# A change to a kernel

A Trainium2 kernel in Tile for eight cores. Each change is traced through the code before it is run; then its result is given, and at the end why.

## The inputs

From the reference program:

~~~python
D_MODEL = 1024
BATCH = 1
SEQ = 512
DEPTH = 2
CONV_WIDTH = D_MODEL
CONV_K = 3
HEAD_DIM = 64
V_HEAD_DIM = 2 * HEAD_DIM
N_DIFF_HEADS = D_MODEL // V_HEAD_DIM
QK_WIDTH = N_DIFF_HEADS * 2 * HEAD_DIM
ATTN_WIDTH = N_DIFF_HEADS * V_HEAD_DIM
ROT_DIM = HEAD_DIM // 4
ROPE_THETA = 500000.0
Q_BLOCK = 128
D_FF = ((8 * D_MODEL // 3 + 255) // 256) * 256
NORM_EPS = 1e-6
N_BRANCHES = 2
IN_WIDTH = 3 * CONV_WIDTH + 2 * QK_WIDTH + ATTN_WIDTH + N_BRANCHES * D_MODEL
kernel_name = "hybrid_gated_conv_diffattn_macaron_encoder"
_drawn_inputs = setup_float32
def setup_float32(seed: int = 0) -> dict:
    key = jax.random.key(0)
    ks = jax.random.split(key, 14)
    nrm = jax.random.normal
    D = D_MODEL
    return {
        "x": nrm(ks[0], (BATCH, SEQ, D), jnp.float32),
        "w_in": nrm(ks[1], (DEPTH, D, IN_WIDTH), jnp.float32) * D ** -0.5,
        "b_gate": nrm(ks[2], (DEPTH, N_BRANCHES * D), jnp.float32) * 0.01,
        "conv_w": nrm(ks[3], (DEPTH, CONV_K, CONV_WIDTH), jnp.float32) * CONV_K ** -0.5,
        "w_conv_out": nrm(ks[4], (DEPTH, CONV_WIDTH, D), jnp.float32) * CONV_WIDTH ** -0.5,
        "w_attn_out": nrm(ks[5], (DEPTH, ATTN_WIDTH, D), jnp.float32) * ATTN_WIDTH ** -0.5,
        "lam_vec": nrm(ks[6], (DEPTH, 4, HEAD_DIM), jnp.float32) * 0.1,
        "subln_w": 1.0 + 0.02 * nrm(ks[7], (DEPTH, V_HEAD_DIM), jnp.float32),
        "w_o": nrm(ks[8], (DEPTH, D, D), jnp.float32) * D ** -0.5,
        "ffn1_w13": nrm(ks[9], (DEPTH, D, 2 * D_FF), jnp.float32) * D ** -0.5,
        "ffn1_w2": nrm(ks[10], (DEPTH, D_FF, D), jnp.float32) * D_FF ** -0.5,
        "ffn2_w13": nrm(ks[11], (DEPTH, D, 2 * D_FF), jnp.float32) * D ** -0.5,
        "ffn2_w2": nrm(ks[12], (DEPTH, D_FF, D), jnp.float32) * D_FF ** -0.5,
        "norm_w": 1.0 + 0.02 * nrm(ks[13], (DEPTH, 6, D), jnp.float32),
    }
def setup_float32(seed=0):
    import zlib
    import numpy as np
    out = dict(_drawn_inputs(seed))
    spreads = {}
    factors = {'b_gate': 8.0, 'subln_w': 3.994}
    for name, (base, spread) in spreads.items():
        noise = np.random.default_rng([zlib.crc32(name.encode()), seed]).standard_normal(out[name].shape)
        drawn = base * np.exp(spread * noise) if base else spread * noise
        out[name] = __import__('jax').numpy.asarray(drawn.astype(out[name].dtype))
    for name, factor in factors.items():
        out[name] = (out[name] * factor).astype(out[name].dtype)
    return out
def setup_inputs():
    return {k: jnp.asarray(v).astype(jnp.bfloat16) for k, v in setup_float32(0).items()}
~~~

## The kernel

This version passes the check below. Parts that the changes do not touch are left out, as marked.

~~~python
import math
import ml_dtypes
import numpy as np
import concourse.bass as bass
from concourse import mybir
from concourse.masks import make_identity
BF = mybir.dt.bfloat16
F32 = mybir.dt.float32
I32 = mybir.dt.int32
ALU = mybir.AluOpType
ACTF = mybir.ActivationFunctionType
AX = mybir.AxisListType
SEQ, D, DEPTH, NK = 512, 1024, 2, 8
DFF, FS = 2816, 352
FBLK = [(0, 128), (128, 128), (256, 96)]
EPS = 1e-6
GROUPS = [list(range(8))]
CLAMP = 43.0
def input_shard_spec():
    ax = ("core_a", "core_b", "hbm")
    return {
        "x": (None, ax, None),
        "conv_w": (None, None, ax),
    }
# ... lines 25 to 43 left out
    def __init__(self, count=1):
        self.count, self.t = count, 0.0
class Stream:
    def __init__(self, gen, prio, at):
        self.gen, self.prio, self.base, self.fin, self.req, self.done = gen, prio, at, at, None, Event()
class Order:
    LAT = 0.13
    def __init__(self, locks):
        self.free = {"pe": 0.0, "act": 0.0, "dve": 0.0, "pool": 0.0, "dma": 0.0}
        self.locks, self.streams, self.cur, self.now = dict(locks), [], None, 0.0
        self.hold = 0
    def spawn(self, gen, prio):
        st = Stream(gen, prio, self.cur.fin if self.cur else 0.0)
        self.streams.append(st)
        return st
    def release(self, lock, n=1):
        self.locks[lock] += n
    def signal(self, ev):
        ev.count -= 1
        ev.t = max(ev.t, self.cur.fin)
    def advance(self, st):
        self.cur = st
        try:
            st.req = next(st.gen)
            if st.req[0] == "op":
                _, eng, cost, dep, prio = st.req
                if dep:
                    st.base = st.fin
        except StopIteration:
            self.signal(st.done)
            self.streams.remove(st)
    def run(self):
        while self.streams:
            best = None
            moved = False
            for st in sorted(self.streams, key=lambda q: q.prio):
                if st.req is None:
# ... lines 81 to 84 left out
                if k == "t":
                    st.fin = max(st.fin, st.base) + st.req[1]
                elif k == "wait":
                    if st.req[1].count > 0:
                        continue
                    st.fin = max(st.fin, st.req[1].t + st.req[2])
                elif k == "clear":
                    if self.hold:
                        continue
                    st.fin = max(st.fin, self.now)
                elif k == "acq":
                    if self.locks[st.req[1]] < st.req[2] + (st.req[3] if len(st.req) > 3 else 0):
                        continue
                    self.locks[st.req[1]] -= st.req[2]
                    st.fin = max(st.fin, self.now)
                else:
                    start = max(st.base, self.free[st.req[1]])
                    pr = st.prio if st.req[4] is None else st.req[4]
                    if best is None or (start, pr) < best[0]:
                        best = ((start, pr), st)
                    continue
                st.req = None
                moved = True
                break
            if moved:
                continue
            assert best is not None, "streams wait for each other"
            (start, _), st = best
            _, eng, cost, _, _ = st.req
# ... lines 114 to 118 left out
def op(eng, cost, dep=True, prio=None):
    return ("op", eng, cost, dep, prio)
def kernel(tc, ins, outs):
    nc = tc.nc
    V, S, T, G, SY = nc.vector, nc.scalar, nc.tensor, nc.gpsimd, nc.sync
# ... lines 124 to 127 left out
    with es:
        cp = es.enter_context(tc.sbuf_pool(name="const", bufs=1))
        wp = es.enter_context(tc.sbuf_pool(name="weights", bufs=1))
        sp = es.enter_context(tc.sbuf_pool(name="work", bufs=2))
        hp = es.enter_context(tc.sbuf_pool(name="xch", bufs=1))
        pp = es.enter_context(tc.psum_pool(name="psum", bufs=1))
        S.preload_act_table_set("natural_log_exp_and_others")
        xin = cp.tile([128, 2, 256], BF, name="xin")
        for h, q in enumerate((SY, S)):
            q.dma_start(out=xin[:, h], in_=ins["x"][0, 32 * h:32 * h + 32, :].rearrange("t (g c) -> g t c", g=4))
        nrm = cp.tile([96, 128], BF, name="nrm")
        S.dma_start(out=nrm[:], in_=ins["norm_w"][:, :, :].rearrange("l i (c p) -> (l i c) p", p=128))
        ident_t = cp.tile([128, 128], BF, name="ident")
        make_identity(nc, ident_t[:])
        ident = ident_t[:]
        ones_t = cp.tile([128, 128], BF, name="ones")
        V.memset(ones_t[:], 1.0 / 1024)
        ones = ones_t[:]
        blk = cp.tile([128, 128], F32, name="blk")
        rows = cp.tile([128, 32], F32, name="rows")
        V.tensor_reduce(rows[:], ident.rearrange("p (g t) -> p t g", t=32), axis=AX.X, op=ALU.add)
        V.tensor_scalar(blk[:].rearrange("p (g t) -> p g t", t=32), rows[:].unsqueeze(1).to_broadcast([128, 4, 32]), 1.0 / 1024, None, op0=ALU.mult)
        vecs = cp.tile([12, 128], BF, name="vecs")
        pid = SY.partition_id()
        quad = T.partition_id() & 3
        lamv = cp.tile([128, DEPTH * 4 * 64], BF, name="lamv")
        wtm = cp.tile([128, 256], BF, name="wtm")
        tab = cp.tile([128, 128 + 2 * SEQ], BF, name="tab")
        perm, tabc, tabs = tab[:, 0:128], tab[:, 128:128 + SEQ], tab[:, 128 + SEQ:128 + 2 * SEQ]
        od = Order({"mm": 8, "z0": 2, "z1": 2, "qt": 3})
        past, pace = [], []
        def mm(*args, **kw):
            past.append((od.now, T.matmul(*args, **kw)))
        def load(dst, src, after=None):
            d = SY.dma_start(out=dst, in_=src)
            if after is not None:
                tc.add_manual_dep(d.ins, after.ins.name, mybir.DependencyInfo(mybir.DependencyClass.Sync, mybir.DependencyReason.DATA), reason="pace weight loads")
                return
            while len(past) > 1 and past[1][0] <= od.now - 1.2:
                past.pop(0)
            if past:
                tc.add_manual_dep(d.ins, past[0][1].ins.name, mybir.DependencyInfo(mybir.DependencyClass.Sync, mybir.DependencyReason.DATA), reason="pace weight loads")
        class Ffn:
            def __init__(self, nm, l):
                self.nm, self.l = nm, l
                self.w13, self.w13s, self.got2, self.used = [], [], Event(), Event(2)
                self.got13, self.got13s = ([[Event(), Event()] for _ in range(4)] for _ in range(2))
                self.quarter = not (nm == "ffn2" and l == DEPTH - 1)
            def load(self):
                src = ins[self.nm + "_w13"]
                first = self.l == 0 and self.nm == "ffn1"
                base = (pid & 4) * 96 + 2048
                if self.quarter:
                    self.w13 = [wp.tile([128, 2, 2, 256], BF, name="w13_%d" % kk, tag="w13_%d" % kk, bufs=2) for kk in range(4)]
                self.w13s = [wp.tile([128, 2, 2, 384], BF, name="w13s%d" % kk, tag="w13s%d" % kk, bufs=1) for kk in range(4)]
                for n in range(8 if self.quarter else 0):
                    kk, gu = (n % 4, n // 4) if first else (n // 2, n % 2)
                    if first and n == 5:
                        yield "wait", started[0], 0.0
                    if not first:
                        yield "clear",
                    yield op("dma", 0.42, False)
                    load(self.w13[kk][:, :, gu, :], src[self.l, kk * 256:(kk + 1) * 256, bass.ds(pid * 256 + gu * DFF, 256)].rearrange("(k p) n -> p k n", p=128), pace[0] if first and n >= 5 else None)
                    od.signal(self.got13[kk][gu])
                if first:
                    yield "wait", started[1], 0.0
                w = 384 if self.quarter else FS
                for n in range(8):
                    kk, gu = n // 2, n % 2
                    yield "clear",
                    yield op("dma", 0.62, False)
                    load(self.w13s[kk][:, :, gu, 0:w], src[self.l, kk * 256:(kk + 1) * 256, bass.ds((base if self.quarter else pid * FS) + gu * DFF, w)].rearrange("(k p) n -> p k n", p=128))
                    od.signal(self.got13s[kk][gu])
                self.w2 = wp.tile([128, 5, D], BF, name="w2", tag="w2", bufs=1)
                src = ins[self.nm + "_w2"]
                for b in range(5 if self.quarter else 3):
                    if self.quarter:
                        m, o = 128, (pid * 256 + 128 * b if b < 2 else base + 128 * (b - 2))
                    else:
                        m, o = FBLK[b][1], pid * FS + FBLK[b][0]
                    yield "clear",
                    yield op("dma", 0.8, False)
                    load(self.w2[0:m, b, :], src[self.l, bass.ds(o, m), :])
                od.signal(self.got2)
        class Zw:
            def __init__(self, l):
                self.l, self.w, self.got, self.used = l, {}, [Event() for _ in range(7)], Event(2)
            def load(self):
                for s in (3, 4, 5, 2, 1, 0, 6):
                    n = 256 if s == 6 else 128
                    self.w[s] = wp.tile([128, 8, n], BF, name="wz%d" % s, tag="wz%d" % s, bufs=1)
                    for a in range(2):
                        yield "clear",
                        yield op("dma", 0.78, False)
                        load(self.w[s][:, 4 * a:4 * a + 4, :], ins["w_in"][self.l, 512 * a:512 * a + 512, bass.ds(pid * n + s * D, n)].rearrange("(k p) n -> p k n", p=128))
                    od.signal(self.got[s])
        class Wo:
            def __init__(self, l):
                self.l, self.w, self.got, self.used = l, [], [Event() for _ in range(3)], Event(2)
            def load(self):
                for i, nm in enumerate(("w_conv_out", "w_attn_out", "w_o")):
                    w = wp.tile([128, 8, D], BF, name=nm, tag=nm, bufs=1)
                    for q in range(8):
                        yield "clear",
                        yield op("dma", 0.82, False)
                        load(w[:, q, :], ins[nm][self.l, q * 128:q * 128 + 128, :])
                    self.w.append(w)
                    od.signal(self.got[i])
        def loader():
            prev = {}
            for l in range(DEPTH):
                for key in ("f1", "z", "o", "f2"):
                    if key == "f2":
                        yield "wait", sts[l]["sent0"], 0.0
                    if l:
                        yield "wait", W[key, l - 1].used, 0.0
                        yield "wait", settled[l - 1], 0.0
                    yield from W[key, l].load()
        hT = [[hp.tile([128, 8, 4, 32], BF, name="hT%d%d" % (h, a)) for a in range(2)] for h in range(2)]
        rs = [[hp.tile([128, 8, 4, 32], BF, name="rs%d%d" % (h, a)) for a in range(2)] for h in range(2)]
        pkc = hp.tile([128, 8, 2, 32], BF, name="pkc")
        pkg = [hp.tile([128, 8, 2, 32], BF, name="pkg%d" % h) for h in range(2)]
        at = [hp.tile([128, 8, 32], BF, name="at%d" % h) for h in range(2)]
        fin = [hp.tile([128, 8, 256], BF, name="fin%d" % h) for h in range(2)]
# ... lines 252 to 254 left out
        slots = iter(cc.sems)
        def xchg(dst, src, cost, **pat):
            od.hold += 1
            yield op("dma", cost, True, 0)
            od.hold -= 1
            s = next(slots)
            inc = cc.remote_dma_broadcast_einops(dst, src, remote_sem=s, **pat)
            cc.wait_inc(s, inc, acquire=[dst])
            yield "t", 0.8
        def ps(tag, shape, dt=F32):
            return pp.tile(shape, dt, name="ps_" + tag, tag=tag, bufs=8)
        lam_init = [0.8 - 0.6 * math.exp(-0.3 * l) for l in range(DEPTH)]
        def late_constants():
            yield "t", 9.0
            yield op("dma", 0.2)
            SY.dma_start(out=vecs[0:6, :], in_=ins["conv_w"][:, :, :].rearrange("l k p -> (l k) p"))
            SY.dma_start(out=vecs[6:8, :], in_=ins["subln_w"][:, :])
            for l in range(DEPTH):
                SY.dma_start(out=vecs[8 + 2 * l:10 + 2 * l, :], in_=ins["b_gate"][l, bass.ds(pid * 256, 256)].rearrange("(g p) -> g p", p=128))
            V.tensor_scalar(cvh[:], cv[:], 0.5, None, op0=ALU.mult)
            yield op("dma", 0.9)
            SY.dma_start(out=tab[:], in_=table[:, :])
            for g in range(4):
                yield op("dma", 0.2)
                SY.dma_start(out=wtm[32 * g:32 * g + 32], in_=ins["norm_w"][DEPTH - 1, 5, 256 * g:256 * g + 256].partition_broadcast(32))
            yield op("dma", 0.4)
            SY.dma_start(out=lamv[:], in_=ins["lam_vec"][:, :, :].rearrange("l a d -> (l a d)").partition_broadcast(128))
            yield "t", 4.0
            yield "acq", "mm", 1
            yield op("pe", 0.15)
            pv = ps("mm", [128, 12], BF)
            T.transpose(pv[:], vecs[:], ident[0:12, 0:12])
# ... lines 287 to 290 left out
            lam_prod = cp.tile([128, DEPTH * 2, 64], F32, name="lam_prod")
# ... lines 292 to 294 left out
            lam_s = cp.tile([128, DEPTH * 2], F32, name="lam_s")
            yield op("dve", 0.3)
            V.tensor_reduce(lam_s[:], lam_prod[:], axis=AX.X, op=ALU.add)
            lam_e = cp.tile([128, DEPTH * 2], F32, name="lam_e")
# ... lines 299 to 302 left out
            V.tensor_tensor(neglam[:], lev[:, :, 1], lev[:, :, 0], op=ALU.subtract)
            for l in range(DEPTH):
                V.tensor_scalar(neglam[:, l:l + 1], neglam[:, l:l + 1], -lam_init[l], None, op0=ALU.add)
                V.tensor_scalar(subw[:, l:l + 1], cx[:, 6 + l:7 + l], 1.0 - lam_init[l], None, op0=ALU.mult)
            for l in range(DEPTH):
                for j in range(3):
                    yield op("dve", 0.2)
                    V.tensor_scalar(taps[:, l, j, :], ident, cx[:, 3 * l + j:3 * l + j + 1], None, op0=ALU.mult)
        def nw(l, i, half):
            t = cvh if half else cv
            b = (l * 6 + i) * 8
            return t[:, b:b + 8].unsqueeze(2).to_broadcast([128, 8, 32])
        def rstd_of(sq, h, keep=None):
            v = sp.tile([128, 32], F32, name="rstd", tag="rstd%d" % h)
            yield "acq", "mm", 1
            yield op("pe", 0.21)
            p = ps("mm", [128, 32])
            for k in range(8):
# ... lines 321 to 323 left out
            S.activation(v[:], v[:], ACTF.Exp, bias=k_zero, scale=-0.5)
            if keep is not None:
                od.spawn(kept(keep, p), 3)
            else:
                od.release("mm")
            return v
        def kept(keep, p):
            yield op("dve", 0.08)
            V.tensor_scalar(keep[:], p[:], EPS, None, op0=ALU.add)
            od.release("mm")
        def bc(y):
            return y[:].unsqueeze(1).to_broadcast([128, 8, 32])
        def ht(tag, h, shape, dt):
            return sp.tile(shape, dt, name=tag, tag="%s%d" % (tag, h), bufs=1)
        class Mean:
            def __init__(self, h, n, weighted=True):
                self.h, self.n, self.i, self.p = h, n, 0, None
                self.ss = sp.tile([128, 2], F32, name="ss", tag="ss%d" % h)
                self.fw = ht("fw", h, [128, 256], F32) if weighted else None
            def add(self, f, width):
                i, self.i = self.i, self.i + 1
                junk = ht("sq", self.h, [128, 256], BF)
                yield op("act", 0.17 + 0.0008 * width)
                S.activation(junk[:, 0:width], f, ACTF.Square, accum_out=self.ss[:, i:i + 1])
            def sum(self, i):
                if i == 0:
                    yield "acq", "mm", 1
                    self.p = ps("mm", [128, 1])
                yield op("pe", 0.25)
                T.matmul(self.p[:], blk[:], self.ss[:, i:i + 1], start=(i == 0), stop=(i == self.n - 1))
            def rstd(self, bias):
                yield op("act", 0.4)
                v = sp.tile([128, 1], F32, name="rstd", tag="rstd%d" % self.h)
                S.activation(v[:], self.p[:], ACTF.Ln, bias=k_eps, scale=1.0)
                od.release("mm")
                S.activation(v[:], v[:], ACTF.Exp, bias=bias, scale=-0.5)
                return v
        def first_norm(h):
            m = Mean(h, 1, False)
            yield from m.add(xin[:, h], 256)
            od.hold += 1
# ... lines 365 to 369 left out
            yield "acq", "mm", 1
            yield op("pe", 0.22)
            pt = ps("mm", [128, 2, 128], BF)
            for c in range(2):
# ... lines 374 to 383 left out
            od.release("mm")
            pace.append(d)
            got_h[h] = sent
            od.hold -= 1
        def rows_of_x(h):
# ... lines 389 to 393 left out
            yield "acq", "mm", 1, 3
            yield op("pe", 0.3)
            p = ps("mm", [128, 2, 128])
            for c in range(2):
                for j, part in enumerate((hi, lo)):
                    for g in range(4):
                        T.matmul(p[32 * g:32 * g + 32, c], part[:, 2 * g + c, :], ident, start=(c == 0 and j == 0), stop=(c == 1 and j == 1), tile_position=(0, 32 * g))
            yield op("act", 0.26)
            x_tm[h] = ht("gz", h, [128, 256], F32)
            S.copy(x_tm[h][:], p[:].rearrange("p c f -> p (c f)"))
            od.release("mm")
        def send(h, hs, a):
            return od.spawn(xchg(hT[h][a][:].rearrange("p r k t -> p r (k t)"), hs[:].rearrange("p k t -> p (k t)"), 0.75, repeat="R p f -> S p R f"), od.cur.prio + 0.01 * a).done
        def bc4(r):
            return r[:].unsqueeze(1).to_broadcast([128, 4, 32])
        def pre_norm(h, l, i, src=None, keep=False):
            yield op("act", 0.31)
            sq = ht("sq", h, [128, 8, 32], BF)
            src = xT[h][:] if src is None else src
            S.activation(sq[:], src, ACTF.Square)
            yield op("dve", 0.34, False)
            xw = ht("fw", h, [128, 8, 32], F32)
            V.tensor_tensor(xw[:], src, nw(l, i, False), op=ALU.mult)
            od.hold += 1
            r = yield from rstd_of(sq, h, msq[h] if keep else None)
# ... lines 419 to 425 left out
            od.hold -= 1
        def squares(h, l, i, half, cross=False):
            sq, fw = ht("sq", h, [128, 8, 32], BF), ht("fw", h, [128, 8, 32], F32)
            s2 = ht("s2", h, [128, 8, 2, 32], BF) if cross else None
            def part(f, ks):
                n = (ks.stop - ks.start) / 8
                yield op("act", 0.08 + 0.2 * n)
                S.activation(sq[:, ks], f, ACTF.Square)
                yield op("dve", 0.07 + 0.27 * n, False)
                V.tensor_tensor(fw[:, ks], f, nw(l, i, half)[:, ks], op=ALU.mult)
                if cross:
                    od.spawn(crossed(ks, n), od.cur.prio)
            def crossed(ks, n):
                yield op("dve", 0.07 + 0.27 * n)
                V.scalar_tensor_tensor(s2[:, ks, 0], fw[:, ks], 2.0, xT[h][:, ks], op0=ALU.mult, op1=ALU.mult)
                yield op("act", 0.08 + 0.2 * n, False)
                S.activation(s2[:, ks, 1], fw[:, ks], ACTF.Square)
                od.signal(ready)
            ready = Event(8)
            return sq, fw, (s2, ready), part
        def post_norm(h, sq, fw):
            r = yield from rstd_of(sq, h)
            yield op("dve", 0.8)
            V.tensor_tensor(fw[:], fw[:], bc(r), op=ALU.mult)
            V.tensor_tensor(xT[h][:], fw[:], xT[h][:], op=ALU.add)
        def junction(h, sq, fw, cross, l, i):
            s2, ready = cross
            od.hold += 1
            ln, sd, r1, rho, c = (sp.tile([128, 32], F32, name=n, tag="%s%d" % (n, h), bufs=1) for n in ("ln", "sd", "r1", "rho", "cc"))
            yield "acq", "mm", 1
            yield op("pe", 0.21)
            p = ps("mm", [128, 32])
            for k in range(8):
# ... lines 459 to 465 left out
            def bulk():
                for a, ks in enumerate((lo, hi)):
                    yield op("dve", 0.2)
                    V.tensor_tensor(Y[:, ks], xT[h][:, ks], bc4(sd), op=ALU.mult)
                    yield op("dve", 0.2)
                    V.tensor_tensor(Y[:, ks], Y[:, ks], fw[:, ks], op=ALU.add)
                    yield op("dve", 0.2)
                    V.tensor_tensor(Yw[:, ks], Y[:, ks], nw(l, i, False)[:, ks], op=ALU.mult)
                    od.signal(made[a])
            def small():
                yield "wait", ready, 0.0
                yield "acq", "mm", 1
                yield op("pe", 0.27)
                p2 = ps("mm", [128, 2, 32])
                for k in range(8):
# ... lines 481 to 497 left out
            scaled = Event()
            od.signal(scaled)
            e = od.spawn(small(), od.cur.prio - 0.01).done
            od.spawn(bulk(), od.cur.prio)
# ... lines 502 to 515 left out
        def warm(need, us, spare=3):
            yield "acq", "mm", 1, spare
            p = ps("mm", [128, 128])
            while begun[0] < need:
                yield op("pe", us, False, 50)
                if begun[0] < need:
                    T.matmul(p[:], idle[:], idle[:], start=True, stop=True)
            od.release("mm")
        def mvh(h, k):
            return hT[h][k // 4][:, :, k % 4, :]
        def as_rt(ap):
            return ap.rearrange("p (r t) -> p r t", t=32)
        def ffn(h, l, i, nxt, pr):
            wt = W["f1" if i == 1 else "f2", l]
            last = nxt is None
            if last:
                od.spawn(rows_of_x(h), 6)
            acts = [None] * 3
            def gate_act(p, b, m, n):
                yield "acq", "z%d" % h, 1
                g = sp.tile([128, 256], F32, name="g", tag="gu%d" % h)
                z = sp.tile([128, 256], F32, name="sgz", tag="sgz%d" % h)
# ... lines 538 to 546 left out
                yield op("act", 0.19 + 0.00082 * n)
                S.activation(z, z, ACTF.Exp, bias=k_zero[0:m], scale=-1.0)
                yield op("dve", 0.07 + 0.00105 * n)
                V.tensor_tensor(z, z, g, op=ALU.mult)
            def swiglu(p, b, m, n, gated):
                yield "wait", gated, 0.0
                yield op("dve", 0.07 + 0.00105 * n)
                acts[b] = ht("act%d_" % b, h, [128, 256], BF)
                V.tensor_tensor(acts[b][0:m, 0:n], zs[b][0:m, 0:n], p[0:m, :], op=ALU.mult)
                od.release("z%d" % h)
                od.release("mm")
            zs = [None] * 3
            gated, done = [None] * 3, [None] * 3
            for n, (b, gu) in enumerate(((0, 0), (0, 1), (1, 0), (1, 1), (2, 0), (2, 1))):
                part4 = wt.quarter and b == 2
                o, m = FBLK[b] if not wt.quarter else (128 * b, 128)
                nt = 192 if part4 else 256
                got, w13 = (wt.got13, wt.w13) if wt.quarter and b < 2 else (wt.got13s, wt.w13s)
                yield "acq", "mm", 1, 2
                p = ps("mm", [128, nt])
                for k in range(0, 8, 2):
                    yield "wait", got[k // 2][gu], 2.0
                    yield "wait", got_h[h][k // 4], 0.0
                    yield op("pe", 0.21 if part4 else 0.265, k == 0 and gu == 0, pr)
                    if h == 0 and n == 0 and k == 0:
                        begun[0] += 1
                    for kk in (k, k + 1):
                        if part4:
                            for j in range(3):
                                mm(as_rt(p[:, 64 * j:64 * j + 64]), w13[k // 2][:, kk % 2, gu, 128 * j:128 * j + 128], hT[h][k // 4][:, bass.ds(quad * 2, 2), kk % 4, :], start=(kk == 0 and j == 0), stop=(kk == 7 and j == 2))
                        else:
                            mm(as_rt(p[0:m, :]), w13[k // 2][:, kk % 2, gu, o:o + m], mvh(h, kk), start=(kk == 0), stop=(kk == 7))
                if gu == 0:
                    gated[b] = od.spawn(gate_act(p, b, m, nt), 2 + 0.02 * b).done
                else:
                    done[b] = od.spawn(swiglu(p, b, m, nt, gated[b]), 1.9 + 0.02 * b).done
            yield "wait", wt.got2, 2.0
            sb = [ht("sb%d_" % a, h, [128, 8, 4, 32], BF) for a in range(2)]
            w2 = wt.w2
            def part(p, j, bs, first):
                if last:
                    yield from rows_part(p, j, bs, first)
                    return
                for jj in range(2):
                    c = (2 * j + jj) * 128
                    yield op("pe", 0.132 * len(bs) if bs[0] == 0 else 0.1, first and jj == 0, pr)
                    for b in bs:
                        if b < 2:
                            mm(p[:, jj, :], w2[:, b, c:c + 128], acts[b][:], start=(b == 0 and jj == 0), stop=False)
                        else:
                            for s in range(3):
                                mm(p[:, jj, bass.ds(quad * 64, 64)], w2[:, 2 + s, c:c + 128], acts[2][:, 64 * s:64 * s + 64], start=False, stop=(s == 2 and jj == 1))
            def rows_part(p, j, bs, first):
                p, c = p[:].rearrange("p a (b f) -> p (a b) f", b=2), 128 * (j // 2)
                for s in range(4):
                    if s % 2 == 0:
                        yield op("pe", 0.132 * len(bs), first and s == 0, pr)
                    tok = 32 * (4 * (j % 2) + s)
                    for b in bs:
                        m = FBLK[b][1]
                        for g in range(4):
                            mm(p[32 * g:32 * g + 32, s], acts[b][0:m, tok:tok + 32], w2[0:m, b, 256 * g + c:256 * g + c + 128], start=(b == 0 and s == 0), stop=(b == 2 and s == 3), tile_position=(0, 32 * g))
            def evac(p, j):
                dst = sb[j // 2][:, :, 2 * (j % 2):2 * (j % 2) + 2, :].rearrange("p s j t -> p j s t")
                src = p[:].rearrange("p j (s t) -> p j s t", t=32)
                if last:
                    dst = sb[j // 2][:].rearrange("p s k t -> p s (k t)")[:, 4 * (j % 2):4 * (j % 2) + 4]
                    src = p[:].rearrange("p a (b f) -> p (a b) f", b=2)
                yield op("dve", 0.6) if j % 2 else op("act", 0.48)
                (V.tensor_copy if j % 2 else S.copy)(dst, src)
                od.release("mm")
            early, outs_ = [], []
            yield "wait", done[0], 0.0
            yield "wait", done[1], 0.0
            for j in range(4):
                yield "acq", "mm", 1, 2
                early.append(ps("mm", [128, 2, 256]))
                yield from part(early[j], j, (0, 1), j == 0)
            if h == 1:
                od.spawn(warm(3 * l + (2 if i == 1 else 4), 0.08, 1), 50)
            yield "wait", done[2], 0.3
            od.hold += 1
            for j in range(4):
                p = early[j]
                yield from part(p, j, (2,), j == 0)
                outs_.append(od.spawn(evac(p, j), 1).done)
            od.signal(wt.used)
            if last:
                mean, summed = Mean(h, 2), Event()
            else:
                sq, fw, cross, norm_part = squares(h, l, i, True)
            def rows_norm(a, f):
                cols = slice(128 * a, 128 * a + 128)
                yield from mean.add(f, 128)
                yield op("dve", 0.2, False)
                V.tensor_tensor(mean.fw[:, cols], f, wtm[:, cols], op=ALU.mult)
                if a:
                    od.release("mm")
                    yield "wait", summed, 0.0
                yield from mean.sum(a)
                od.signal(summed)
            def reduce_part(a):
                for e in outs_[2 * a:2 * a + 2]:
# ... lines 650 to 653 left out
                if a:
                    yield "acq", "mm", 1
                    yield op("pe", 0.53)
                    f = ps("mm", [128, 4, 32])
                    for r in range(8):
# ... lines 659 to 672 left out
            for e in [od.spawn(reduce_part(a), 0.01 * a + 0.1 * h).done for a in range(2)]:
                yield "wait", e, 0.0
            if not last:
                yield from post_norm(h, sq, fw)
                yield from pre_norm(h, *nxt, keep=h == 0 and nxt[1] == 2)
                return
            r = yield from mean.rstd(k_lnhalf)
# ... lines 680 to 685 left out
            def store(q):
                rows = slice(64 * q, 64 * q + 64)
                yield from xchg(fin[h][rows], fo[rows], 0.75, repeat="R p f -> S p R f")
                yield op("dma", 1.5)
                for j in (2 * q, 2 * q + 1):
                    (S if h and j % 2 else SY).dma_start(out=dst[h, j], in_=fin[h][32 * j:32 * j + 32, :, :])
            for q in range(2):
                od.spawn(store(q), 0.1 * q)
        def proj(h, wz, s, p, pr, first, cols=slice(0, 128)):
            yield "wait", wz.got[s], 2.0
            for k in range(8):
                if k % 2 == 0:
                    yield "wait", got_h[h][k // 4], 0.0
                    yield op("pe", 0.265, first and k == 0, pr)
                    if h == 0 and first and k == 0:
                        begun[0] += 1
                mm(as_rt(p), wz.w[s][:, k, cols], mvh(h, k), start=(k == 0), stop=(k == 7))
        def mixer(h, l, st, pr):
            wz, wo = W["z", l], W["o", l]
            hs = slice(h * 256, h * 256 + 256)
            def rotate(i, p, dst, ev):
# ... lines 707 to 710 left out
                V.scalar_tensor_tensor(c[:], p[:, 0, :], sc, tabc[:, hs], op0=ALU.mult, op1=ALU.mult)
                yield op("dve", 0.34, False)
                V.scalar_tensor_tensor(s[:], p[:, 0, :], sc, tabs[:, hs], op0=ALU.mult, op1=ALU.mult)
                yield op("pe", 0.27)
                mm(p[:, 1, :], ident, c[:], start=True, stop=False)
                mm(p[:, 1, :], perm, s[:], start=False, stop=True)
                yield op("act", 0.26)
                S.copy(dst, p[:, 1, :])
                od.release("mm")
                od.signal(ev)
            def value(p):
                yield op("act", 0.26)
# ... lines 723 to 725 left out
                yield "acq", "mm", 1
                yield op("pe", 0.15)
                pt = ps("mm", [128, 2, 128], BF)
                for i in range(2):
# ... lines 730 to 732 left out
                od.release("mm")
                od.signal(st["vd"])
            def conv_h(p, hc):
                yield op("dve", 0.33)
                V.tensor_copy(hc[:], p[:])
                od.release("mm")
            def conv_in(p, hc, hd):
                yield "wait", hd, 0.0
                yield op("dve", 0.34)
                V.tensor_tensor(st["u"][:, 1:513].rearrange("p (r h t) -> p h r t", h=2, t=32)[:, h], as_rt(p[:]), as_rt(hc[:]), op=ALU.mult)
                od.release("mm")
                od.signal(st["rest"])
            def conv_gate(p):
                yield op("act", 0.26)
                S.copy(st["bg"][:].rearrange("p (r h t) -> p h r t", h=2, t=32)[:, h], as_rt(p[:]))
                od.release("mm")
                od.signal(st["rest"])
            def gates(p):
                z = ht("gz", h, [128, 2, 256], F32)
# ... lines 752 to 762 left out
                yield from xchg(pkg[h][:].rearrange("p r g t -> p r (g t)"), st["pkg"][h][:].rearrange("p r g t -> p r (g t)"), 0.4, rearrange="R p S f -> S p R f")
                od.signal(st["gated"][h])
            a_done, hd = None, None
            hc = ht("hc", h, [128, 256], BF)
            for n, sec in enumerate(("kqvhcbg", "kvhcbqg")[h]):
                yield "acq", "mm", 1, 2
                p = ps("mm", [128, 2, 256] if sec in "kqg" else [128, 256])
                if sec == "g":
                    for g in range(2):
                        yield from proj(h, wz, 6, p[:, g, :], pr, False, slice(g * 128, g * 128 + 128))
                else:
                    yield from proj(h, wz, {"b": 0, "c": 1, "h": 2, "q": 3, "k": 4, "v": 5}[sec], p[:, 0, :] if sec in "kq" else p[:], pr, n == 0)
                if sec == "k":
                    od.spawn(rotate(1, p, st["k"][:, hs], st["kd"]), 1.0)
                elif sec == "q":
                    od.spawn(rotate(0, p, st["q"][h][:], st["q"][2 + h]), 1.2)
                elif sec == "v":
                    od.spawn(value(p), 1.2)
                elif sec == "h":
                    hd = od.spawn(conv_h(p, hc), 1.25).done
                elif sec == "c":
                    od.spawn(conv_in(p, hc, hd), 1.25)
                elif sec == "b":
                    od.spawn(conv_gate(p), 1.25)
                else:
                    od.spawn(gates(p), 1.4 + h)
                if n == 2:
                    a_done = od.spawn(attn_half(h, st, l), 1 + 0.2 * h).done
                    if h == 0:
                        od.spawn(conv(st, l), 1.3)
            od.signal(wz.used)
            yield "wait", a_done, 0.0
            yield "wait", wo.got[1], 2.0
# ... lines 796 to 798 left out
            def mixed(a, p):
                jj = slice(4 * a, 4 * a + 4)
                r2 = lambda ap: ap.rearrange("p (r g) t -> p r g t", g=2)
                yield "wait", st["gated"][h], 0.0
                yield op("dve", 0.2, True, 0.5)
                V.tensor_tensor(r2(t[:, jj]), r2(p[:]), pkg[h][:, 4 + 2 * a:6 + 2 * a], op=ALU.mult)
                od.release("mm")
                yield "wait", st["conv"][h], 0.0
                yield op("dve", 0.2, True, 0.5)
                V.tensor_tensor(y[:, jj], t[:, jj], st["yc"][:, jj, h], op=ALU.add)
            for j in range(8):
                if j % 4 == 0:
                    yield "acq", "mm", 1
                    p = ps("mm", [128, 4, 32])
                if j % 2 == 0:
                    yield op("pe", 0.43, j == 0, 0.5 + 0.1 * h)
                for k in range(8):
                    mm(p[:, j % 4], wo.w[1][:, k, j * 128:(j + 1) * 128], at[h][:, k, :], start=(k == 0), stop=(k == 7))
# ... lines 817 to 820 left out
            p2 = ps("mm", [128, 8, 32])
            for k in range(8):
                if k % 4 == 0:
                    yield "wait", ys[k // 4], 0.0
                if k % 2 == 0:
                    yield op("pe", 0.43, k % 4 == 0, 0.5 + 0.1 * h)
                for j in range(8):
                    mm(p2[:, j], wo.w[2][:, k, j * 128:(j + 1) * 128], y[:, k, :], start=(k == 0 and j == 0), stop=(k == 7 and j == 7))
            od.signal(wo.used)
            if h == 0:
                od.spawn(warm(3 * l + 3, 0.08), 50)
            sq, fw, cross, norm_part = squares(h, l, 3, False, h == 0)
            yield from norm_part(p2[:], slice(0, 8))
            od.release("mm")
# ... lines 835 to 840 left out
            for a in range(2):
                yield "wait", got_h[h][a], 0.0
            od.signal(settled[l])
        def conv(st, l):
            wo = W["o", l]
            yield "wait", st["rest"], 0.0
            yield "acq", "mm", 1
            yield op("pe", 0.8)
            p = ps("mm", [128, 512])
            for j in range(3):
# ... lines 851 to 858 left out
            p = ps("mm", [128, 8, 2, 32])
            for j in range(8):
                if j % 2 == 0:
                    yield op("pe", 0.53, j == 0)
                for k in range(8):
                    mm(p[:, j], wo.w[0][:, k, j * 128:(j + 1) * 128], pkc[:, k], start=(k == 0), stop=(k == 7))
            both = Event(2)
            def gate_conv(h):
                yield "wait", st["gated"][h], 0.0
                yield op("dve", 0.34)
                V.tensor_tensor(st["yc"][:, :, h].rearrange("p (r g) t -> p r g t", g=2), p[:, :, h].rearrange("p (r g) t -> p r g t", g=2), pkg[h][:, 0:4], op=ALU.mult)
                od.signal(st["conv"][h])
                both.count -= 1
                if both.count == 0:
                    od.release("mm")
            for h in range(2):
                od.spawn(gate_conv(h), 0.6 + 0.6 * h)
        def attn_qt(h, qt, st, l, ah):
            yield "acq", "qt", 1
            nm = sp.tile([128, 2], F32, name="nm", bufs=3)
            pb = sp.tile([128, 2, 512], BF, name="pb", bufs=3)
            a = sp.tile([128, 512], BF, name="a", bufs=3)
            aT = sp.tile([128, 4, 128], BF, name="aT", bufs=3)
            r = sp.tile([128, 1], F32, name="r", bufs=3)
            ep = sp.tile([128, 1], F32, name="ep", bufs=3)
            junk = sp.tile([128, 128], BF, name="junk", bufs=3)
            def softmax(c):
                yield "acq", "mm", 1
                yield op("pe", 0.27)
                s = ps("mm", [128, 512])
                mm(s[:], st["q"][h][64 * c:64 * c + 64, qt * 128:qt * 128 + 128], st["k"][64 * c:64 * c + 64, :], start=True, stop=True)
                yield op("dve", 0.6)
                V.tensor_reduce(nm[:, c:c + 1], s[:], axis=AX.X, op=ALU.max, negate=True)
                yield op("act", 0.66)
                S.activation(pb[:, c, :], s[:], ACTF.Exp, bias=nm[:, c:c + 1], scale=1.0, accum_out=ah["s"][:, qt, c:c + 1])
                od.release("mm")
                if c:
# ... lines 896 to 906 left out
            if h == 0:
                od.signal(st["lead"])
            yield "acq", "mm", 1
            yield op("pe", 0.27)
            pt = ps("mm", [128, 4, 128], BF)
            for k in range(4):
# ... lines 913 to 917 left out
            yield "acq", "mm", 1
            yield op("pe", 0.27)
            o = ps("mm", [128, 128])
            for k in range(4):
# ... lines 922 to 928 left out
            on = sp.tile([128, 128], BF, name="on", bufs=3)
            V.tensor_scalar(on[:], o[:], y, None, op0=ALU.mult)
            od.release("mm")
            yield "acq", "mm", 1
            yield op("pe", 0.08)
            pt = ps("mm", [128, 128], BF)
            T.transpose(pt[:], on[:], ident)
# ... lines 936 to 939 left out
        def attn_half(h, st, l):
# ... lines 941 to 952 left out
            if h == 0:
                od.signal(st["sent0"])
            yield from xchg(at[h][:], as_rt(ah["snd"][:]), 0.3, rearrange="R p S f -> S p R f")
        W = {}
        for l in range(DEPTH):
            W["f1", l], W["f2", l], W["z", l], W["o", l] = Ffn("ffn1", l), Ffn("ffn2", l), Zw(l), Wo(l)
        xT = [cp.tile([128, 8, 32], F32, name="xT%d" % h) for h in range(2)]
        msq = [cp.tile([128, 32], F32, name="msq%d" % h) for h in range(2)]
# ... lines 961 to 963 left out
        neglam = cp.tile([128, DEPTH], F32, name="neglam")
        subw = cp.tile([128, DEPTH], F32, name="subw")
        cv = cp.tile([128, 96], F32, name="cv")
        cvh = cp.tile([128, 96], F32, name="cvh")
        cx = cp.tile([128, 12], F32, name="cx")
        gb = cp.tile([128, 4], F32, name="gb")
        idle = cp.tile([128, 128], BF, name="idle")
        V.memset(idle[:], 0.0)
        kb = cp.tile([128, 5], F32, name="kb")
        taps = cp.tile([128, DEPTH, 3, 128], BF, name="taps")
# ... lines 974 to 976 left out
        st = {
            "q": [sp.tile([128, 256], BF, name="q%d" % h, tag="q%d" % h, bufs=1) for h in range(2)],
            "k": sp.tile([128, 512], BF, name="kT", bufs=1),
            "v": sp.tile([128, 4, 128], BF, name="vv_", bufs=1),
            "u": sp.tile([128, 514], BF, name="u", bufs=1),
            "bg": sp.tile([128, 512], BF, name="bg", bufs=1),
            "pkc": sp.tile([128, 8, 2, 32], BF, name="pkc", bufs=1),
            "pkg": [sp.tile([128, 8, 2, 32], BF, name="pkg", tag="pkg%d" % h, bufs=1) for h in range(2)],
            "yc": sp.tile([128, 8, 2, 32], F32, name="yc", bufs=1),
# ... lines 986 to 990 left out
        def half(h):
            yield from first_norm(h)
            od.signal(started[h])
            for l in range(DEPTH):
                pr = 3 + l + 0.1 * h
                yield from ffn(h, l, 1, (l, 2), pr)
                yield from mixer(h, l, sts[l], pr + 0.2)
                yield from ffn(h, l, 5, (l + 1, 0) if l + 1 < DEPTH else None, pr + 0.4)
# ... lines 999 to 1006 left out
            pv = ps("mm", [128, 96], BF)
# ... lines 1008 to 1015 left out
            px = ps("mm", [128, 2, 2, 128], BF)
# ... lines 1017 to 1024 left out
        E = mybir.EngineType
# ... lines 1026 to 1030 left out
~~~

## The check

Each version is built for the chip and then run in the instruction-level simulator with its race detector on. The run must end, and the outputs must be finite and agree with the reference within bounds. A version can fail by a data race, a semaphore race, a deadlock, NaN or inf, wrong values, a read of memory that it has not written, or a refusal by the build. The simulator fills memory that was never written with NaN and refuses most reads of bytes that still belong to an earlier tile. Tile gives a tile its slot at its first write; tiles of one tag take their slots in the order in which the code first writes them, while other ready work may be reordered; a deadlock over slots is found when the kernel is built.

## Change 1, to the kernel above

~~~diff
--- before.py
+++ after.py
@@ -172,7 +172,7 @@
                 self.nm, self.l = nm, l
                 self.w13, self.w13s, self.got2, self.used = [], [], Event(), Event(2)
                 self.got13, self.got13s = ([[Event(), Event()] for _ in range(4)] for _ in range(2))
-                self.quarter = not (nm == "ffn2" and l == DEPTH - 1)
+                self.quarter = (nm, l) not in (("ffn1", 0), ("ffn2", DEPTH - 1))
             def load(self):
                 src = ins[self.nm + "_w13"]
                 first = self.l == 0 and self.nm == "ffn1"
@@ -181,23 +181,23 @@
                     self.w13 = [wp.tile([128, 2, 2, 256], BF, name="w13_%d" % kk, tag="w13_%d" % kk, bufs=2) for kk in range(4)]
                 self.w13s = [wp.tile([128, 2, 2, 384], BF, name="w13s%d" % kk, tag="w13s%d" % kk, bufs=1) for kk in range(4)]
                 for n in range(8 if self.quarter else 0):
+                    kk, gu = n // 2, n % 2
+                    yield "clear",
+                    yield op("dma", 0.42, False)
+                    load(self.w13[kk][:, :, gu, :], src[self.l, kk * 256:(kk + 1) * 256, bass.ds(pid * 256 + gu * DFF, 256)].rearrange("(k p) n -> p k n", p=128))
+                    od.signal(self.got13[kk][gu])
+                w = 384 if self.quarter else FS
+                for n in range(8):
                     kk, gu = (n % 4, n // 4) if first else (n // 2, n % 2)
                     if first and n == 5:
                         yield "wait", started[0], 0.0
                     if not first:
                         yield "clear",
-                    yield op("dma", 0.42, False)
-                    load(self.w13[kk][:, :, gu, :], src[self.l, kk * 256:(kk + 1) * 256, bass.ds(pid * 256 + gu * DFF, 256)].rearrange("(k p) n -> p k n", p=128), pace[0] if first and n >= 5 else None)
-                    od.signal(self.got13[kk][gu])
+                    yield op("dma", 0.62, False)
+                    load(self.w13s[kk][:, :, gu, 0:w], src[self.l, kk * 256:(kk + 1) * 256, bass.ds((base if self.quarter else pid * FS) + gu * DFF, w)].rearrange("(k p) n -> p k n", p=128), pace[0] if first and n >= 5 else None)
+                    od.signal(self.got13s[kk][gu])
                 if first:
                     yield "wait", started[1], 0.0
-                w = 384 if self.quarter else FS
-                for n in range(8):
-                    kk, gu = n // 2, n % 2
-                    yield "clear",
-                    yield op("dma", 0.62, False)
-                    load(self.w13s[kk][:, :, gu, 0:w], src[self.l, kk * 256:(kk + 1) * 256, bass.ds((base if self.quarter else pid * FS) + gu * DFF, w)].rearrange("(k p) n -> p k n", p=128))
-                    od.signal(self.got13s[kk][gu])
                 self.w2 = wp.tile([128, 5, D], BF, name="w2", tag="w2", bufs=1)
                 src = ins[self.nm + "_w2"]
                 for b in range(5 if self.quarter else 3):
@@ -589,10 +589,12 @@
                     return
                 for jj in range(2):
                     c = (2 * j + jj) * 128
-                    yield op("pe", 0.132 * len(bs) if bs[0] == 0 else 0.1, first and jj == 0, pr)
+                    yield op("pe", 0.132 * len(bs) if bs[0] == 0 else 0.1 if wt.quarter else 0.132, first and jj == 0, pr)
                     for b in bs:
                         if b < 2:
                             mm(p[:, jj, :], w2[:, b, c:c + 128], acts[b][:], start=(b == 0 and jj == 0), stop=False)
+                        elif not wt.quarter:
+                            mm(p[:, jj, :], w2[0:96, 2, c:c + 128], acts[2][0:96], start=False, stop=(jj == 1))
                         else:
                             for s in range(3):
                                 mm(p[:, jj, bass.ds(quad * 64, 64)], w2[:, 2 + s, c:c + 128], acts[2][:, 64 * s:64 * s + 64], start=False, stop=(s == 2 and jj == 1))
~~~

### Trace

1. Hunks in order.
 - `self.quarter` is now False for `("ffn1", 0)` as well as for the last ffn2.
 - `Ffn.load`: the `w13` loop loses its first-call order, wait and pacing. The `w13s` loop gains `(n % 4, n // 4)`, the `started[0]` wait, `pace[0]` and a conditional `clear`. Tags `w13_%d` (2 bufs), `w13s%d` (1 buf) and `w2`; width `w` is 352 or 384.
 - `part` in `ffn`: a cost change, and a new branch with one matmul over `w2[0:96, 2]` and `acts[2][0:96]` into `p[:, jj, :]`.

2. Which columns does core `pid` load? With `quarter` False, `w = FS` = 352 and the start is `pid * FS + gu * DFF`. Core 0 takes 0..351 and 2816..3167; core 7 ends at 2464+2816+352 = 5632 = 2*DFF, in bounds. Eight times 352 is 2816, so each hidden column is covered once. The `w2` rows are `pid * FS + FBLK[b][0]` with heights 128, 128, 96, the same 352 indices. The cross-core sum therefore counts every hidden column exactly once over all tokens; the quarter scheme reached the same sum with the last 768 columns split by token group.

3. Trips of the first load. n=0..3 give kk 0..3 with gu 0; n=4 gives (0,1); n=5 waits `started[0]`, then gives (1,1); n=7 gives (3,1). All eight (kk, gu) pairs occur and each signals `got13s[kk][gu]` once. Could `pace[0]` be read from an empty list? `first_norm` holds `pace.append(d)`, and `half` signals `started[h]` only after `yield from first_norm(h)`. The wait at n=5 precedes the argument's evaluation, so the entry exists. `first_norm` is partly left out, but its printed lines take nothing from the loader, and no cycle shows.

4. Does the consumer look where the loader wrote? `got, w13 = (wt.got13, wt.w13) if wt.quarter and b < 2 else (wt.got13s, wt.w13s)` selects `w13s` for all b here. `self.w13` stays `[]` and is never indexed, since the `w13` loop is `range(8 if self.quarter else 0)`. The reads are o:o+m = 0:128, 128:256 and 256:352, inside the 352 written; columns 352..383 remain unread. `part4` is False, so nt = 256 and the third group writes `p[0:96, :]`.

5. Does the third block's activation cover what `part` reads? `swiglu` writes `acts[b][0:m, 0:n]` with m=96, n=256; the new matmul reads `acts[2][0:96]`, whose width is 256. `w2[0:96, 2, c:c + 128]` was loaded by `w2[0:m, b, :]` with m=96. K is 96 on both operands, both start at partition 0, and the output is 128 by 256. `gate_act` is partly left out; its printed exponent uses `k_zero[0:m]`, consistent with m=96.

6. PSUM bits in `early[j]`: [128,2,256] F32 is 2048 bytes, one bank. The b=0, jj=0 matmul has start and clears the bank; jj=1 has no start and overwrites cleared columns, as the Trainium skill describes for one bank with disjoint columns. Then b=2 adds with start=False on both jj, where bits are set. Stop falls at jj=1, the final matmul of the bank. `evac` is spawned after `part(p, j, (2,), ...)` and reads columns all written.

7. Slots. `w13_%d` now goes first to ffn2 of layer 0, then ffn1 of layer 1: two tiles for two buffers. `w13s%d` has one buffer: ffn1/0, ffn2/0, ffn1/1, ffn2/1. Can ffn2/0 write while ffn1/0 still needs the slot? The loader waits `sts[l]["sent0"]`, signalled in `attn_half`, partly left out; the previous version already read `w13s` for b=2, the last ffn1 group in each half, so the final reader's position is unmoved. Tile also makes the reuse wait for the readers' release. `w2` keeps its user order. No tile shape or buffer count grows.

8. Did the moved waits lose protection? Dropping `clear` in the first load removes only a modelled delay while `hold` is non-zero. `load` with `after=None` tolerates an empty `past`. The `started[1]` wait still precedes `w2`. Data ordering comes from Tile dependencies, so earlier issue into fresh slots changes timing alone. The quarter loop for other calls still yields `clear` and the (n // 2, n % 2) order its readers accept by event.

9. The riskiest new access is the 96-row matmul on `acts[2]`, closed by `acts[b][0:m, 0:n]` with m=96, n=256. Residual doubt lies in unseen parts of `gate_act` and in the altered schedule. The forecast is a pass.

Verdict before the run: it passes the check (chance of passing: 88 in 100).

### Result

The version passed the check.

## Why change 1 passed

A near version read memory that it had not written, or went out of bounds:

~~~text
concourse.bass_interp.WorkerFailure: Worker process crashed during simulation: 2 (exit code 1), 3 (exit code 1), 5 (exit code 1), 7 (exit code 1), 8 (exit code 1)
Worker 2 raised RuntimeError: Attempt to read data for sbuf tensor w2_295 (id: 69) accessed memory that's partially uninitialized
(The other workers' errors are in this exception's `raised`, and on stderr.)
~~~

From that version to this one:

~~~diff
--- before.py
+++ after.py
@@ -590,8 +590,10 @@
                 for jj in range(2):
                     c = (2 * j + jj) * 128
-                    yield op("pe", 0.132 * len(bs) if bs[0] == 0 else 0.1, first and jj == 0, pr)
+                    yield op("pe", 0.132 * len(bs) if bs[0] == 0 else 0.1 if wt.quarter else 0.132, first and jj == 0, pr)
                     for b in bs:
                         if b < 2:
                             mm(p[:, jj, :], w2[:, b, c:c + 128], acts[b][:], start=(b == 0 and jj == 0), stop=False)
+                        elif not wt.quarter:
+                            mm(p[:, jj, :], w2[0:96, 2, c:c + 128], acts[2][0:96], start=False, stop=(jj == 1))
                         else:
                             for s in range(3):
~~~

The easiest place to break was `part` in `ffn`. With `quarter` False for `("ffn1", 0)`, the loader runs `range(3)` over `FBLK`, so `w2` holds blocks 0 and 1 in full, block 2 in rows 0 to 95, and nothing in blocks 3 and 4. The new `elif not wt.quarter` reads exactly `w2[0:96, 2, c:c + 128]` against `acts[2][0:96]`, which `swiglu` writes as `acts[b][0:m, 0:n]` with m=96, n=256.

The near version lacks that branch, so the case falls into the `else`: `w2[:, 2 + s, ...]` for s = 0 to 2, over all 128 rows. Worker 2's message says that a `w2` tensor was read "partially uninitialized". The message does not name the read, but every other read of `w2` in the kernel stays inside the rows that its call loaded, so it is one of these three. "Partially" fits s=0, block 2, where 32 of 128 rows were never written; blocks 3 and 4 were not written at all.

The `else` also stands in the kernel before the change. There the only non-quarter call is the last ffn2, and `if last:` sends it to `rows_part`, whose reads are `w2[0:m, b, ...]`.

The deciding rule is the check's own, stated under "The check" and enforced in the message: bytes must be written before they are read. What the near version's products would be on a chip was not run.

The trace in hindsight. The forecast was right, and by the real cause. Step 5 decided it: it matched the 96 rows loaded by `w2[0:m, b, :]` and written by `acts[b][0:m, 0:n]` to the new operands. Recounted: 8 × 352 = 2816, core 7 ends at 5632, `early[j]` is 2048 bytes, and the eight (kk, gu) pairs each occur once. Step 9 named the 96-row matmul on `acts[2]` as the riskiest access; the near run, which lacks that matmul, stopped on `w2`, whose block 2 is the matmul's other operand and which step 5 had closed for the version that passed. Steps 3, 5 and 7 leaned partly on the left-out `first_norm`, `gate_act` and `attn_half`; the pass settles those doubts and the altered schedule for the simulator only.

To carry over. When a mode flag is switched for one more call, follow every branch that the call now reaches, and compare the rows and blocks each one reads with what that mode's loader writes, since an earlier return may have kept the old user of the mode out of the unsafe branch.
